# A change to a kernel

A Trainium2 kernel in raw Bass. Each change is traced through the code before it is run; then its result is given, and at the end why.

## The inputs

From the reference program:

~~~python
D_MODEL = 2048
BATCH = 1
SEQ = 256
DEPTH = 1
CHUNK = 64
N_MIXERS = 2
N_RWKV = (DEPTH + N_MIXERS - 1) // N_MIXERS
N_MAMBA = DEPTH // N_MIXERS
RWKV_HEAD = 64
RWKV_HEADS = D_MODEL // RWKV_HEAD
LORA_DECAY = 96
LORA_ICLR = 96
LORA_VALUE = 64
LORA_GATE = 256
GN_EPS = 64e-5
SSM_INNER = 2 * D_MODEL
SSM_HEAD = 64
SSM_HEADS = SSM_INNER // SSM_HEAD
SSM_GROUPS = 8
SSM_HPG = SSM_HEADS // SSM_GROUPS
SSM_STATE = 128
SSM_CONV = 4
SSM_BC = SSM_GROUPS * SSM_STATE
SSM_CONV_DIM = SSM_INNER + 2 * SSM_BC
SSM_PROJ = SSM_INNER + SSM_CONV_DIM + SSM_HEADS
FFN_HIDDEN = 5504
FFN_CONV = 3
RMS_EPS = 1e-6
N_MOD = 6
ATTN_WIDTH = D_MODEL // 2
HEAD_DIM = 64
N_Q_HEADS = ATTN_WIDTH // HEAD_DIM
N_KV_HEADS = 2
GROUP = N_Q_HEADS // N_KV_HEADS
KV_WIDTH = N_KV_HEADS * HEAD_DIM
WINDOW = 128
BLOCK = 128
RNN_WIDTH = D_MODEL - ATTN_WIDTH
RNN_HEAD_DIM = 128
N_RNN_HEADS = RNN_WIDTH // RNN_HEAD_DIM
MIX_WIDTH = ATTN_WIDTH + RNN_WIDTH
D_FF = 4 * D_MODEL
EPS = 1e-6
def setup_inputs(seed=0):
    out = dict(first_inputs(seed))
    for name, value in second_inputs(seed + 1).items():
        if name != "x":
            out[name + "_2"] = value
    return out
def setup_inputs(seed=0):
    import zlib
    import numpy as np
    out = dict(_drawn_inputs(seed))
    spreads = {}
    factors = {'rwkv_w1': 3.418,
     'rwkv_w2': 3.391,
     'rwkv_a0': 2.79,
     'rwkv_ln_b': 8.0,
     'ffn_conv_b': 8.0,
     'rnn_lb_logits_2': 8.0,
     'rnn_norm_gain_2': 2.827,
     'attn_sinks_2': 2.728,
     'attn_out_gain_2': 3.177}
    for name, (base, spread) in spreads.items():
        noise = np.random.default_rng([zlib.crc32(name.encode()), seed]).standard_normal(out[name].shape)
        drawn = base * np.exp(spread * noise) if base else spread * noise
        out[name] = jnp.asarray(drawn.astype(out[name].dtype))
    for name, factor in factors.items():
        out[name] = (out[name] * factor).astype(out[name].dtype)
    return out
~~~

## The kernel

This version passes the check below. Parts that the changes do not touch are left out, as marked.

~~~python
from contextlib import ExitStack
import numpy as np
import concourse.bass as bass
from concourse import mybir
ALU = mybir.AluOpType
ACT = mybir.ActivationFunctionType
AX = mybir.AxisListType.X
F32 = mybir.dt.float32
FR = mybir.dt.float32r
U32 = mybir.dt.uint32
P = 128
T = 256
# ... lines 13 to 34 left out
    at, out = 0, {}
# ... lines 36 to 45 left out
class Steps:
    def __init__(self, sem, names):
        self.sem, self.n = sem, len(names)
        self.place = {name: i + 1 for i, name in enumerate(names)}
    def __call__(self, b, name):
        return self.sem, b * self.n + self.place[name]
def weave(*streams):
    streams = [x for x in streams if x is not None]
    while streams:
        for x in list(streams):
            if next(x, "end") == "end":
                streams.remove(x)
# ... lines 58 to 66 left out
def two_blocks(nc, A):
    ctx = ExitStack()
    with ctx:
        def sem(name):
            return ctx.enter_context(nc.semaphore("s_" + name))
        def sb(stack, name, shape, dt=F32):
            return stack.enter_context(nc.sbuf_tensor(name, shape, dt))
# ... lines 74 to 130 left out
        end_r = len(stream)
# ... lines 132 to 135 left out
        end_f = len(stream)
        stream += flat(g_p)
        end_p = len(stream)
# ... lines 139 to 141 left out
        end_m = len(stream)
# ... lines 143 to 149 left out
        s_sc, s_bt, s_ga, s_gb = sem("sc"), sem("bt"), sem("ga"), sem("gb")
        s_sq, s_sqmm, s_ms, s_rt, s_rst = sem("sq"), sem("sqmm"), sem("ms"), sem("rt"), sem("rst")
# ... lines 152 to 154 left out
        s_rm, s_xn, s_pm, s_pg = sem("rm"), sem("xn"), sem("pm"), sem("pg")
        s_utz, s_ut, s_cv, s_cv1, s_cv2, s_sl, s_gv = (
            sem("utz"), sem("ut"), sem("cv"), sem("cv1"), sem("cv2"), sem("sl"), sem("gv"))
        s_fh, s_fl = sem("fh"), sem("fl")
        s_y0, s_y1, s_y2 = sem("y0"), sem("y1"), sem("y2")
        s_m64, s_lw0, s_lw1, s_z0 = sem("m64"), sem("lw0"), sem("lw1"), sem("z0")
        s_bi, s_kdd, s_kz, s_kd, s_vtp, s_vt, s_mk, s_am0 = (
# ... lines 162 to 177 stand in the diff
                   + "sq0 sq1 sq2 rt0 sq3 rt1 rt2 rt3".split())
        gV = Steps(sem("gV"), "lb0 lb2 lb3 lbr lb4 lb5 ff ky cs fc d0 d1 d2 d3 s0 p0 s1 p1".split()
                   + [x for n in range(1, 8) for x in ([f"s{n + 1}", f"p{n + 1}"] if n < 7 else [])
                      + [f"L{n}_{g}" for g in range(4)]]
                   + "rs0 rs1 rs2 rc0 om0 rs3 rc1 om1 rc2 om2 rc3 om3".split())
        hP = [Steps(sem(f"hP{k}"), "sc0 tr0 av0 sc1 tr1 av1".split()) for k in range(3)]
        hA = [Steps(sem(f"hA{k}"), "ex0 pr0 pt0 ex1 pr1 pt1 at".split()) for k in range(3)]
        hV = [Steps(sem(f"hV{k}"), "ss0 mx0 nm0 dn0 rc0 ss1 mx1 nm1 dn1 rc1".split()) for k in range(3)]
# ... lines 186 to 198 left out
        BT = sb(ctx, "BT", [P, 96])
        SC = sb(ctx, "SC", [P, 16])
        GA = sb(ctx, "GA", [P, 16])
        GB = sb(ctx, "GB", [P, 16])
        OMKA = sb(ctx, "OMKA", [P, 16])
        STA = sb(ctx, "STA", [P, T])
        RST = sb(ctx, "RST", [P, T])
# ... lines 206 to 212 stand in the diff
            if tag in "ab":
                ACC[tag] = sb(stack, f"ACC{tag}", [P, 2, 1024])
        def weight_rings(stack, tag):
# ... lines 216 to 221 left out
        SG = sb(st_a, "SG", [P, 2, T])
# ... lines 223 to 235 left out
        st_s = ExitStack()
        W2 = sb(st_s, "W2", [96, 256])
        A2 = sb(st_s, "A2", [96, 256])
        G2 = sb(st_s, "G2", [P, 2, 256])
# ... lines 240 to 258 stand in the diff
        Y1, Y2 = (z[:, 0:2, :].rearrange("p i t -> p (i t)") for z in (MX, XX))
        Y1i, Y2i = (z.rearrange("p (i t) -> p i t", i=2) for z in (Y1, Y2))
        st_b = ExitStack()
# ... lines 262 to 306 left out
        ident, ones, blk = cst("ident"), cst("ones"), cst("blk")
        lmask, istack, gmask = cst("lmask"), cst("istack"), cst("gmask")
        cwo, cbo = VOFF["ffn_conv_w"][0], VOFF["ffn_conv_b"][0]
        def b2(x):
            return x[:, :].rearrange("p (i t) -> p i t", i=2)
        def b4(x):
            return x[:, :].rearrange("p (m n) -> p m n", m=4)
        def b8(x):
            return x[:, :].rearrange("p (g t) -> p g t", g=8)
# ... lines 316 to 339 left out
        def barrier(e, tally, counted=True):
            if counted:
                e.drain().then_inc(s_bar, 1)
            e.wait_ge(s_bar, 4 * tally.up("bar"))
# ... lines 344 to 382 left out
        A_READ = {"z": (aA, "s1"), "a": (aA, "a1"), "n": (aV, "max"), "bt0": (aA, "bkt0"), "bt1": (aA, "bkt1"),
                  "g0": (aV, "gm0"), "g1": (aV, "gm1"), "g2": (aV, "gm2"), "g3": (aV, "gm3"), "bb": (aV, "bo"),
                  "bv": (aA, "uv1")}
        def a_bank(b, name):
            return banks[6 + (11 * b + A_USES.index(name)) % 2]
        def a_before(b, name):
            u = 11 * b + A_USES.index(name) - 2
            if u < 0:
# ... lines 391 to 397 stand in the diff
        def g_bank(name):
            return banks[6 + G_USES.index(name) % 2]
        def g_read(name):
# ... lines 401 to 404 left out
        head_streams = [((0, 3, 6), 0), ((1, 4, 7), 2), ((2, 5), 4)]
        at_done = {}
        for k, (tiles, base) in enumerate(head_streams):
# ... lines 408 to 414 stand in the diff
        for (a, a_end), (f1, f2) in zip(thirds, g_f):
# ... lines 416 to 422 stand in the diff
        for i, item in enumerate(stream):
            seen[i % RAWN] += 16 * len(item["parts"])
            landed.append((s_raw[i % RAWN], seen[i % RAWN]))
        def sync_program(sp):
            for i, item in enumerate(stream):
                slot = i % RAWN
                for tag, lo, hi, bar in ring_of:
# ... lines 430 to 442 left out
        def tensor_program(pe):
            tally = Tally()
# ... lines 445 to 472 left out
            def gemm(gm, acts, ready, limit):
                for g, chunks in enumerate(gm.groups):
                    nt = n_tiles(gm, g)
                    for ch in chunks:
# ... lines 477 to 480 left out
                        for kk_, k in enumerate(ch["ks"]):
                            if g == 0:
                                pe.wait_ge(*ready(k))
                            for t in range(nt):
# ... lines 485 to 488 left out
                                bank = banks[i % 7]
# ... lines 490 to 497 left out
            def stage_a(b):
                s, j0 = sets[b % 3], 2 * b
                AR, BKT, BO = s["AR"], s["BKT"], s["BO"]
                def take(name):
                    before = a_before(b, name)
                    if before:
                        pe.wait_ge(*before)
                    return a_bank(b, name)
                pe.wait_ge(s_lw0, 32 * b + 32)
                bank = take("z")
# ... lines 508 to 511 left out
                bank = take("a")
# ... lines 513 to 515 left out
                mm.then_inc(aP.sem, 1)
                yield
                yield
                pe.wait_ge(*aA(b, "sq"))
                pe.matmul(take("n")[:, :], blk, kp[:, :], start=True, stop=True).then_inc(aP.sem, 1)
# ... lines 521 to 526 left out
                pe.wait_ge(*aV(b, "bk"))
                for gg in range(2):
                    bank = take(f"bt{gg}")
                    for m in range(4):
# ... lines 531 to 545 stand in the diff
                bank = take("bv")
                for g in range(4):
                    mm = pe.transpose(bank[:, g * P:(g + 1) * P],
                                      HV[:, j0 + g // 2, 1 + P * (g % 2):1 + P * (g % 2) + P], ident)
                mm.then_inc(aP.sem, 1)
# ... lines 551 to 625 stand in the diff
                    if c < 3:
# ... lines 627 to 660 stand in the diff
                yield
            def heads(k):
# ... lines 663 to 692 left out
            def hgrn():
                def take(name):
                    before = g_before(name)
                    if before:
                        pe.wait_ge(*before)
                    return g_bank(name)
# ... lines 699 to 701 left out
                for g4 in range(4):
                    bank = take(f"it{g4}")
# ... lines 704 to 711 left out
                for g4 in range(4):
                    bank = take(f"d{g4}")
# ... lines 714 to 722 left out
                for li, h in levels:
# ... lines 724 to 727 left out
                    if li == 0:
                        ev = DE[:, 0, :].rearrange("p (b t) -> p b t", t=2 * h)
                        for g4 in range(2):
                            bank = take(f"L0_{g4}")
# ... lines 732 to 737 left out
                    else:
                        part = DE[:, li % 2, :].rearrange("p (g t) -> p g t", t=P)
                        for g4 in range(4):
                            bank = take(f"L{li}_{g4}")
# ... lines 742 to 783 left out
            barrier(pe, tally)
            walk(0)
# ... lines 786 to 792 stand in the diff
                weave(stage_t(r), stage_s(r - 1) if r else None, stage_a(r + 1) if r < 7 else None)
            weave(stage_s(7))
            barrier(pe, tally)
# ... lines 796 to 805 left out
            barrier(pe, tally)
            rms("p", ND)
            gemm(g_p, xc, lambda k: (s_xl, split_at["p"] + k + 1), g_p.end)
            barrier(pe, tally)
# ... lines 810 to 827 left out
        def scalar_program(act):
            tally = Tally()
# ... lines 830 to 891 left out
            def stage_a(b):
                s, j0 = sets[b % 3], 2 * b
                BKT, UV = s["BKT"], s["UV"]
# ... lines 895 to 901 left out
                act.wait_ge(*aP(b, "a"))
# ... lines 903 to 905 left out
                a.then_inc(aA.sem, 1)
                yield
                act.wait_ge(*aV(b, "kk"))
                act.activation(kp[:, :], kk[:, :], ACT.Square).then_inc(aA.sem, 1)
                yield
                act.wait_ge(*aV(b, "cum"))
                act.activation(pp[:, :], cum[:, :], ACT.Exp, scale=-KAPPA).then_inc(aA.sem, 1)
                yield
                act.wait_ge(*aG(b, "pm"))
                act.activation(pm[:, :], pm[:, :], ACT.Exp, scale=-KAPPA).then_inc(aA.sem, 1)
                act.activation(cum[:, :], cum[:, :], ACT.Exp, scale=KAPPA).then_inc(aA.sem, 1)
                act.wait_ge(*aV(b, "max"))
                act.activation(kp[:, :], kp[:, :], ACT.Sqrt).then_inc(aA.sem, 1)
                yield
                yield
# ... lines 921 to 931 stand in the diff
                for gg in range(2):
# ... lines 933 to 968 stand in the diff
                for c in range(4):
                    u0 = 64 if c % 2 == 0 else 0
# ... lines 971 to 984 stand in the diff
                yield
                act.wait_ge(*sV(b, "var"))
                act.activation(Y2, Y2, ACT.Sqrt).then_inc(sA.sem, 1)
                yield
                act.wait_ge(*sV(b, "nrm"))
                for i in range(2):
                    a = act.activation(Y1i[:, i, :], Y1i[:, i, :], ACT.Identity, scale=vec("rwkv_ln_w", j0 + i, 1),
                                       bias=vec("rwkv_ln_b", j0 + i, 1))
                a.then_inc(sA.sem, 1)
                yield
                yield
# ... lines 996 to 1096 left out
            barrier(act, tally)
# ... lines 1098 to 1100 left out
                    walk(j // 5)
                xa_hi("r", j)
            gemm(g_r, g_v.end, evac_to(to_r), mix_hook("k"))
# ... lines 1104 to 1113 stand in the diff
            for j in range(ND):
                act.activation(XB[:, j, 0:T], R[:, j, :], ACT.Copy).then_inc(s_xh, 1)
            gemm(g_o, lim, evac_to(to_r))
            rms("o", [R[:, j, :] for j in range(ND)], lambda j: (s_ev, g_o.tile_end))
# ... lines 1118 to 1206 left out
        def vector_program(dve):
            tally = Tally()
# ... lines 1209 to 1335 left out
            def split_all(stage, dst):
                for j in range(ND):
                    dve.wait_ge(s_xh, split_at[stage] + j + 1)
                    dve.tensor_tensor(dst(j)[:, T:2 * T], R[:, j, :], dst(j)[:, 0:T].bitcast(F32),
# ... lines 1340 to 1346 stand in the diff
                for i in range(2):
                    d = dve.tensor_scalar(b2(kk)[:, i, :], K[:, j0 + i, :], vec("rwkv_k_k", j0 + i, 1), None,
                                          ALU.mult)
                d.then_inc(aV.sem, 1)
                dve.wait_ge(*aA(b, "s1"))
                dve.tensor_tensor_scan(cum[:, :], M64[:, :], sig[:, :], 0.0, ALU.mult, ALU.add).then_inc(aV.sem, 1)
                yield
                yield
                dve.wait_ge(*aP(b, "n"))
                dve.tensor_scalar(kp[:, :], a_bank(b, "n")[:, :], 1e-24, None, ALU.max).then_inc(aV.sem, 1)
# ... lines 1357 to 1364 stand in the diff
                dve.tensor_tensor(AR[:, :, 64:128], R[:, j0:j0 + 2, :].rearrange("p i (c t) -> p (i c) t", c=4),
                                  b8(pp), ALU.mult).then_inc(aV.sem, 1)
                yield
                dve.wait_ge(*aA(b, "rt"))
                dve.reciprocal(kp[:, :], kp[:, :]).then_inc(aV.sem, 1)
                dve.wait_ge(*aV(b, "rec"))
                dve.tensor_tensor(kk[:, :], kk[:, :], kp[:, :], ALU.mult).then_inc(aV.sem, 1)
                yield
                dve.wait_ge(*aA(b, "a1"))
                dve.wait_ge(*aV(b, "kkn"))
                for i in range(2):
                    d = dve.tensor_scalar(b2(kp)[:, i, :], b2(a_)[:, i, :], vec("rwkv_k_a", j0 + i, 1),
                                          OMKA[:, j0 + i:j0 + i + 1], ALU.mult, ALU.add)
                d.then_inc(aV.sem, 1)
                dve.wait_ge(*aA(b, "pm"))
                dve.scalar_tensor_tensor(out=AR[:, :, 0:64], in0=b8(kk), scalar=-1.0, in1=b8(pm), op0=ALU.mult,
                                         op1=ALU.mult).then_inc(aV.sem, 1)
                yield
# ... lines 1383 to 1390 stand in the diff
                yield
                for i in range(2):
                    d = dve.scalar_tensor_tensor(out=b2(BO)[:, i, :], in0=R[:, j0 + i, :],
                                                 scalar=vec("rwkv_r_k", j0 + i, 1), in1=b2(kp)[:, i, :],
# ... lines 1395 to 1434 stand in the diff
                    u1 = u0 + 64
# ... lines 1436 to 1467 stand in the diff
                dve.wait_ge(*sV(b, "rec"))
                dve.tensor_tensor(Y1, Y1, Y2, ALU.mult).then_inc(sV.sem, 1)
                yield
# ... lines 1471 to 1477 stand in the diff
                bank = banks[2 * k]
                for n, tile in enumerate(tiles):
                    for hp in range(2):
# ... lines 1481 to 1488 left out
                        dve.scalar_tensor_tensor(out=SS[:, s, 128:384], in0=bank[:, 128:384], scalar=0.125,
                                                 in1=BI[:, hq, :], op0=ALU.mult,
                                                 op1=ALU.add).then_inc(hV[k].sem, 1)
# ... lines 1492 to 1626 left out
            barrier(dve, tally)
# ... lines 1628 to 1633 left out
                if j:
                    xa_lo("r", j - 1)
            gemm(g_r, g_v.end, evac_to(to_r), mix_hook("k"))
# ... lines 1637 to 1643 stand in the diff
            for r in range(8):
                weave(stage_t(r), stage_s(r - 1) if r else None, stage_a(r + 1) if r < 7 else None)
            weave(stage_s(7))
            barrier(dve, tally)
# ... lines 1648 to 1652 left out
            dve.tensor_scalar(GA[:, :], MOD[:, 64:80], 1.0, None, ALU.add).then_inc(s_ga, 1)
# ... lines 1654 to 1732 left out
        def gpsimd_program(pool):
            tally = Tally()
# ... lines 1735 to 1748 left out
            def residual(stage):
                pool.wait_ge(s_rst, rms_no[stage] + 1)
                for j in range(ND):
                    if j % 3 != 2:
                        u = mx_at[stage] + j
                        pool.wait_ge(*mx_done[u - 4])
                        pool.tensor_tensor(MX[:, u % 4, :], R[:, j, :], RST[:, :], ALU.mult).then_inc(s_rm, 1)
            def stage_a(b):
                j0, UV = 2 * b, sets[b % 3]["UV"]
                yield
                if b < 7:
                    pool.wait_ge(*aP(b, "a"))
                    load_wa(b + 1)
                yield
                pool.wait_ge(*aV(b, "cum"))
                pool.tensor_tensor(pm[:, :], cum[:, :], sig[:, :], ALU.subtract).then_inc(aG.sem, 1)
                yield
                yield
                yield
                pool.wait_ge(*aV(b, "kkn"))
                pool.wait_ge(*aA(b, "a1"))
                pool.tensor_tensor(sig[:, :], kk[:, :], a_[:, :], ALU.mult).then_inc(aG.sem, 1)
                yield
                pool.wait_ge(*aV(b, "kp"))
                pool.tensor_tensor(b2(kp), K[:, j0:j0 + 2, :], b2(kp), ALU.mult).then_inc(aG.sem, 1)
# ... lines 1774 to 1781 stand in the diff
                pool.memset(UV[64:128, :, 0, :], 0.0).then_inc(aG.sem, 1)
                pool.wait_ge(*aG(b, "zu0"))
                pool.memset(UV[0:64, :, 1, :], 0.0).then_inc(aG.sem, 1)
                yield
                yield
            def stage_s(b):
                for _ in range(13):
                    yield
                if b < 7:
                    pool.wait_ge(*sP(b, "g"))
                    load_g(b + 1)
                for _ in range(4):
                    yield
# ... lines 1795 to 1801 left out
            barrier(pool, tally)
            for stage in ("r", "k", "v"):
                for j in range(ND):
                    shifted(stage, j)
            barrier(pool, tally)
# ... lines 1807 to 1819 stand in the diff
            weave(stage_s(7))
            barrier(pool, tally)
# ... lines 1822 to 1824 left out
            barrier(pool, tally)
            barrier(pool, tally)
# ... lines 1827 to 1834 left out
            barrier(pool, tally)
# ... lines 1836 to 1850 left out
        at, n = COFF[name]
# ... lines 1852 to 1861 left out
    for lv in range(6):
# ... lines 1863 to 1908 left out
~~~

## The check

Each version is built for the chip and then run in the instruction-level simulator with its race detector on. The run must end, and the outputs must be finite and agree with the reference within bounds. A version can fail by a data race, a semaphore race, a deadlock, NaN or inf, wrong values, a read of memory that it has not written, or a refusal by the build. The simulator fills memory that was never written with NaN and refuses most reads of bytes that still belong to an earlier tile.

## Change 1, to the kernel above

~~~diff
--- before.py
+++ after.py
@@ -162,16 +162,14 @@
             sem("bi"), sem("kdd"), sem("kz"), sem("kd"), sem("vtp"), sem("vt"), sem("mk"), sem("am0"))
         s_out, s_pn = sem("out"), sem("pn")
         aP = Steps(sem("aP"), "z a n bt0 bt1 g0 g1 g2 g3 bb bv".split())
-        aA = Steps(sem("aA"), "s1 a1 sq pp pm cu rt bkd1 bkt0 bkt1 uv1".split())
+        aA = Steps(sem("aA"), "s1 a1 sq pp pm cu rt bkt0 bkt1 uv1".split())
         aV = Steps(sem("aV"), "kk cum max ar1 rec kkn kp ar0 bk1 bk bo1 gm0 gm1 gm2 gm3 bo".split())
         aG = Steps(sem("aG"), "pm ka kp zu0 zu".split())
         tP = Steps(sem("tP"), [f"{x}{lv}" for lv in range(6) for x in "wtq" if x != "t" or 0 < lv < 5])
-        tA = Steps(sem("tA"), ["ad"] + [f"{x}{lv}" for lv in range(6) for x in ("wd", "qd")])
         tV = Steps(sem("tV"), [f"{x}{lv}" for lv in range(6) for x in "wtq" if x != "t" or lv < 5])
         sP = Steps(sem("sP"), "u0 t0 s0 y0 u1 t1 s1 y1 u2 t2 s2 y2 u3 t3 y3 g m1 m2".split())
         sA = Steps(sem("sA"), "r0 r1 r2 r3 y1 sq rt ln".split())
-        sV = Steps(sem("sV"), ("u0 stt0 sd0 st0 u1 stt1 sd1 st1 u2 stt2 sd2 st2 u3 "
-                               "mean var rec nrm add out").split())
+        sV = Steps(sem("sV"), "u0 st0 u1 stt1 st1 u2 stt2 st2 u3 mean var rec nrm add out".split())
         gP = Steps(sem("gP"), [f"it{g}" for g in range(4)] + [f"d{g}" for g in range(4)] + ["L0_0", "L0_1"]
                    + [f"L{n}_{g}" for n in range(1, 8) for g in range(4)] + "o0 o1 n0 o2 n1 o3 n2 n3".split())
         gA = Steps(sem("gA"), "lb f q g ln it0 it1 it2 it3 p0 p1 L0_0 L0_1 p2 p3 p4 p5 p6 p7".split()
@@ -206,7 +204,10 @@
         MX = sb(ctx, "MX", [P, 4, T])
         XX = sb(ctx, "XX", [P, 3, T])
         R = sb(ctx, "R", [P, ND, T])
-        banks = [ctx.enter_context(nc.psum_tensor(f"ps{i}", [P, 512], F32)) for i in range(8)]
+        pair_wt = ctx.enter_context(nc.psum_tensor("ps01", [P, 2, 512], F32))
+        pair_q = ctx.enter_context(nc.psum_tensor("ps23", [P, 2, 512], F32))
+        banks = [pair_wt[:, 0, :], pair_wt[:, 1, :], pair_q[:, 0, :], pair_q[:, 1, :]]
+        banks += [ctx.enter_context(nc.psum_tensor(f"ps{i}", [P, 512], F32)) for i in range(4, 8)]
         RAW, ACC, WH, WL = {}, {}, {}, {}
         def raw_ring(stack, tag):
             RAW[tag] = sb(stack, f"RAW{tag}", [P, RAWN, 2048])
@@ -240,19 +241,14 @@
         M64 = sb(st_s, "M64", [P, 512])
         sig, cum, pm, pp, a_, kk, kp = [sb(st_s, f"b{i}", [P, 512]) for i in range(7)]
         BK = sb(st_s, "BK", [P, 8, 128])
-        BKD = sb(st_s, "BKD", [P, 8, 2, 128])
-        AD = sb(st_s, "AD", [P, 8, 128])
         TS = sb(st_s, "TS", [P, 8, 64])
-        QS = sb(st_s, "QS", [P, 8, 64])
         WS = sb(st_s, "WS", [P, 8, 64])
-        WD = sb(st_s, "WD", [P, 8, 128])
+        QSS = [sb(st_s, f"QS{q}", [P, 8, 64]) for q in range(2)]
         ST = sb(st_s, "ST", [P, 2, 64])
         STT = sb(st_s, "STT", [P, 2, 64])
-        SD = sb(st_s, "SD", [P, 2, 128])
         sets = [{n: sb(st_s, f"{n}{q}", shape) for n, shape in (
             ("AR", [P, 8, 128]), ("GM", [P, 16, 128]), ("BKT", [P, 8, 128]), ("UV", [P, 4, 2, 128]),
-            ("BO", [P, 512]), ("DM", [P, 8, 2]), ("DC", [P, 8]))} for q in range(3)]
-        QDS = [sb(st_s, f"QD{q}", [P, 8, 128]) for q in range(2)]
+            ("BO", [P, 512]), ("DC", [P, 8]))} for q in range(3)]
         st_s.close()
         st_a.close()
         RS = RST[:, :].rearrange("p (m n) -> p m n", m=4)
@@ -391,7 +387,18 @@
                 return None
             steps, step = A_READ[A_USES[u % 11]]
             return steps(u // 11, step)
-        U_BANK, T_BANK, S_BANK = (4, 5, 4, 5), (5, 4, 5, 4), (4, 5, 4, None)
+        Y_BANK, U_BANK = banks[4], banks[5]
+        QUADRANTS = ([q for j in range(4) for q in ((j, 0), (4 + j, 64))]
+                     + [q for j in range(4) for q in ((4 + j, 0), (j, 64))])
+        def pair_at(pair, m, u0):
+            return pair[u0:u0 + 64, m // 4, 64 * (m % 4):64 * (m % 4) + 64]
+        def pair_all(pair):
+            return pair[:, :, 0:256].rearrange("p k (m t) -> p k m t", m=4)
+        def two4(x):
+            return x[:, :, :].rearrange("p (k m) t -> p k m t", k=2)
+        def gm_index(m, u0):
+            par = 0 if u0 else 1
+            return 2 * (4 * (m // 4) + 2 * (m // 2 % 2) + par) + m % 2
         levels = list(enumerate((128,) + LEVELS))
         G_USES = ([f"it{g}" for g in range(4)] + [f"d{g}" for g in range(4)] + ["L0_0", "L0_1"]
                   + [f"L{n}_{g}" for n in range(1, 8) for g in range(4)])
@@ -408,7 +415,6 @@
             for n, tile in enumerate(tiles):
                 at_done[tile] = hA[k](n, "at")
         bkv = BK[:, :, :].rearrange("p (g c) (s n) -> p g (c s) n", c=2, s=2)
-        adv = AD[:, :, :].rearrange("p (g h) n -> p g h n", h=2)
         QR, FR_, IR, GR = (PJ[:, 10 + 8 * n:18 + 8 * n, :] for n in range(4))
         de1 = DE[:, 1, :].rearrange("p (j t) -> p j t", j=8)
         f_uses = []
@@ -416,7 +422,7 @@
             for g, chunks in enumerate(f1.groups):
                 i0 = a + 2 * g
                 f_uses.append((i0, min(2, a_end - i0)))
-        ring_of = [("a", 0, end_r, 0), ("b", end_r, end_f, 4), ("c", end_f, end_p, 5), ("d", end_p, end_m, 7)]
+        ring_of = [("a", 0, end_r, 0), ("b", end_r, end_f, 3), ("c", end_f, end_p, 4), ("d", end_p, end_m, 6)]
         def tag_of(i):
             return next(tag for tag, lo, hi, _ in ring_of if lo <= i < hi)
         landed, seen = [], [0] * RAWN
@@ -531,15 +537,16 @@
                         mm = pe.transpose(bank[:, m * P:(m + 1) * P], BK[:, 4 * gg + m, :], ident)
                     mm.then_inc(aP.sem, 1)
                 yield
-                pe.wait_ge(*aA(b, "bkd1"))
                 pe.wait_ge(*aV(b, "ar0"))
-                for gg in range(4):
-                    bank = take(f"g{gg}")
+                for gg in range(2):
+                    bank = [take(f"g{2 * gg + h}") for h in range(2)]
                     for m in range(4):
-                        g, h = 2 * gg + m // 2, m % 2
-                        mm = pe.matmul(bank[:, m * P:(m + 1) * P], BKD[:, g, h, :], AR[:, g, :], start=True,
-                                       stop=True)
-                    mm.then_inc(aP.sem, 1)
+                        for h in range(2):
+                            o = slice(64 * h, 64 * h + 64)
+                            mm = pe.matmul(bank[h][:, m * P:(m + 1) * P], BK[o, 4 * gg + m, :], AR[o, 4 * gg + m, :],
+                                           start=True, stop=True)
+                            if m == 3:
+                                mm.then_inc(aP.sem, 1)
                     yield
                 pe.wait_ge(*aV(b, "bo1"))
                 pe.matmul(take("bb")[:, :], blk, BO[:, :], start=True, stop=True).then_inc(aP.sem, 1)
@@ -551,75 +558,71 @@
                 yield
                 yield
             def stage_t(b):
-                QD = QDS[b % 2]
-                yield
-                pe.wait_ge(*tA(b, "ad"))
+                GM, QS = sets[b % 3]["GM"], QSS[b % 2]
+                yield
+                pe.wait_ge(*aV(b, "gm3"))
+                if b:
+                    pe.wait_ge(*tV(b - 1, "q5"))
                 for lv in range(6):
                     if lv:
                         pe.wait_ge(*tV(b, f"t{lv - 1}"))
-                    elif b:
-                        pe.wait_ge(*tV(b - 1, "w5"))
-                    for m in range(8):
-                        mm = pe.matmul(banks[0][:, m * 64:(m + 1) * 64], AD[:, m, :],
-                                       istack if lv == 0 else TS[:, m, :], start=True, stop=True)
+                    for m, u0 in QUADRANTS:
+                        rows = slice(u0, u0 + 64)
+                        mm = pe.matmul(pair_at(pair_wt, m, u0), GM[rows, gm_index(m, u0), 0:64],
+                                       istack[rows, :] if lv == 0 else TS[rows, m, :], start=True, stop=True)
                     mm.then_inc(tP.sem, 1)
                     yield
-                    if 0 < lv < 5:
-                        pe.wait_ge(*tV(b, f"w{lv}"))
-                        pe.wait_ge(*tA(b, f"qd{lv - 1}"))
-                        for m in range(8):
-                            mm = pe.matmul(banks[1][:, m * 64:(m + 1) * 64], QD[:, m, :], WS[:, m, :],
-                                           start=True, stop=True)
-                        mm.then_inc(tP.sem, 1)
-                        yield
-                    pe.wait_ge(*tA(b, f"wd{lv}"))
+                    pe.wait_ge(*tV(b, f"w{lv}"))
                     if lv:
                         pe.wait_ge(*tV(b, f"q{lv - 1}"))
-                    elif b:
-                        pe.wait_ge(*tV(b - 1, "q5"))
-                    for m in range(8):
-                        mm = pe.matmul(banks[2][:, m * 64:(m + 1) * 64], WD[:, m, :],
-                                       istack if lv == 0 else QS[:, m, :], start=True, stop=True)
+                    if 0 < lv < 5:
+                        for m, u0 in QUADRANTS:
+                            rows = slice(u0, u0 + 64)
+                            mm = pe.matmul(pair_at(pair_wt, m, u0), QS[rows, m, :], WS[rows, m, :], start=True,
+                                           stop=True)
+                        mm.then_inc(tP.sem, 1)
+                    for m, u0 in QUADRANTS:
+                        rows = slice(u0, u0 + 64)
+                        mm = pe.matmul(pair_at(pair_q, m, u0), WS[rows, m, :],
+                                       istack[rows, :] if lv == 0 else QS[rows, m, :], start=True, stop=True)
                     mm.then_inc(tP.sem, 1)
+                    yield
                     yield
                 yield
             def stage_s(b):
                 s = sets[b % 3]
-                AR, GM, BKT, UV, QD = s["AR"], s["GM"], s["BKT"], s["UV"], QDS[b % 2]
-                yv = banks[3][:, :].rearrange("p (i c t) -> p i c t", i=2, c=4)
+                AR, GM, BKT, UV, QS = s["AR"], s["GM"], s["BKT"], s["UV"], QSS[b % 2]
+                yv = Y_BANK[:, :].rearrange("p (i c t) -> p i c t", i=2, c=4)
                 pe.wait_ge(*aA(b, "uv1"))
                 pe.wait_ge(*aG(b, "zu"))
                 pe.wait_ge(*aV(b, "gm3"))
                 if b:
-                    pe.wait_ge(*sV(b - 1, "var"))
+                    pe.wait_ge(*sV(b - 1, "out"))
                 for c in range(4):
                     par, cp = c % 2, c // 2
                     u0 = 64 if par == 0 else 0
                     u1 = u0 + 64
-                    bu, bt, bs = U_BANK[c], T_BANK[c], S_BANK[c]
                     if c:
-                        pe.wait_ge(*sV(b, f"sd{c - 1}"))
+                        pe.wait_ge(*sV(b, f"st{c - 1}"))
                     for i in range(2):
                         g = i * 4 + c
-                        if c:
-                            pe.matmul(banks[bu][u0:u1, i * P:(i + 1) * P], AR[:, g, 0:64], SD[:, i, :], start=True,
-                                      stop=False, skip_group_check=True)
                         for h in range(2):
-                            mm = pe.matmul(banks[bu][u0:u1, i * P + h * 64:i * P + h * 64 + 64],
-                                           GM[:, 2 * g + h, 0:64], UV[:, 2 * i + cp, par, h * 64:h * 64 + 64],
+                            o, k = i * P + h * 64, slice(64 * h, 64 * h + 64)
+                            if c:
+                                pe.matmul(U_BANK[u0:u1, o:o + 64], AR[k, g, 0:64], ST[k, i, :], start=True, stop=False,
+                                          skip_group_check=True)
+                            mm = pe.matmul(U_BANK[u0:u1, o:o + 64], GM[:, 2 * g + h, 0:64], UV[:, 2 * i + cp, par, k],
                                            start=(c == 0), stop=True, skip_group_check=True)
                     mm.then_inc(sP.sem, 1)
                     yield
                     pe.wait_ge(*sA(b, f"r{c}"))
                     if c == 0:
-                        pe.wait_ge(*tA(b, "qd5"))
-                        if b:
-                            pe.wait_ge(*sV(b - 1, "out"))
+                        pe.wait_ge(*tV(b, "q5"))
                     for i in range(2):
                         for h in range(2):
-                            o = slice(i * P + h * 64, i * P + h * 64 + 64)
-                            mm = pe.matmul(banks[bt][u0:u1, o], QD[:, (i * 2 + cp) * 2 + h, u0:u1],
-                                           RS[:, 2 * i + h, :], start=True, stop=True)
+                            o = 256 + i * P + h * 64
+                            mm = pe.matmul(U_BANK[u0:u1, o:o + 64], QS[u0:u1, (i * 2 + cp) * 2 + h, :],
+                                           RS[u0:u1, 2 * i + h, :], start=True, stop=True)
                     mm.then_inc(sP.sem, 1)
                     yield
                     pe.wait_ge(*sV(b, f"u{c}"))
@@ -627,34 +630,32 @@
                         pe.wait_ge(*aA(b, "bkt1"))
                         for i in range(2):
                             for h in range(2):
-                                mm = pe.matmul(banks[bs][64 * h:64 * h + 64, i * 64:i * 64 + 64],
-                                               BKT[:, 4 * i + c, h * 64:h * 64 + 64],
-                                               UV[:, 2 * i + cp, par, h * 64:h * 64 + 64], start=True, stop=True)
+                                k = slice(64 * h, 64 * h + 64)
+                                mm = pe.matmul(U_BANK[k, i * 64:i * 64 + 64], BKT[:, 4 * i + c, k],
+                                               UV[:, 2 * i + cp, par, k], start=True, stop=True)
                         mm.then_inc(sP.sem, 1)
-                    if c == 0 and b:
-                        pe.wait_ge(*sA(b - 1, "y1"))
                     for i in range(2):
                         g = i * 4 + c
-                        if c:
-                            pe.matmul(yv[:, i, c, :], SD[:, i, :], AR[:, g, 64:128], start=True, stop=False,
-                                      skip_group_check=True)
                         for h in range(2):
-                            mm = pe.matmul(yv[64 * h:64 * h + 64, i, c, :],
-                                           UV[:, 2 * i + cp, par, h * 64:h * 64 + 64], GM[:, 2 * g + h, 64:128],
+                            k = slice(64 * h, 64 * h + 64)
+                            if c:
+                                pe.matmul(yv[k, i, c, :], ST[k, i, :], AR[k, g, 64:128], start=True, stop=False,
+                                          skip_group_check=True)
+                            mm = pe.matmul(yv[k, i, c, :], UV[:, 2 * i + cp, par, k], GM[:, 2 * g + h, 64:128],
                                            start=(c == 0), stop=True, skip_group_check=True)
                     mm.then_inc(sP.sem, 1)
                     yield
                 pe.wait_ge(s_lw1, 16 * b + 16)
                 for i in range(2):
                     for k in range(2):
-                        mm = pe.matmul(banks[5][:, i * T:(i + 1) * T], G2[:, k, i * P:(i + 1) * P], SG[:, k, :],
+                        mm = pe.matmul(U_BANK[:, i * T:(i + 1) * T], G2[:, k, i * P:(i + 1) * P], SG[:, k, :],
                                        start=(k == 0), stop=(k == 1))
                 mm.then_inc(sP.sem, 1)
                 pe.wait_ge(*sA(b, "y1"))
-                pe.matmul(banks[4][:, :], blk, Y1, start=True, stop=True).then_inc(sP.sem, 1)
+                pe.matmul(Y_BANK[:, :], blk, Y1, start=True, stop=True).then_inc(sP.sem, 1)
                 yield
                 pe.wait_ge(*sA(b, "sq"))
-                pe.matmul(banks[4][:, :], blk, Y2, start=True, stop=True).then_inc(sP.sem, 1)
+                pe.matmul(Y_BANK[:, :], blk, Y2, start=True, stop=True).then_inc(sP.sem, 1)
                 yield
                 yield
                 yield
@@ -786,7 +787,6 @@
             walk(2)
             for gm, which in ((g_r, "r"), (g_k, "k"), (g_v, "v")):
                 gemm(gm, xa, lambda k, which=which: (s_xl, split_at[which] + k + 1), g_v.end)
-            barrier(pe, tally)
             barrier(pe, tally)
             weave(stage_a(0))
             for r in range(8):
@@ -921,11 +921,6 @@
                 yield
                 yield
                 yield
-                act.wait_ge(*aV(b, "bk"))
-                if b:
-                    act.wait_ge(*aP(b - 1, "g3"))
-                act.activation(BKD[0:64, :, 0, :], BK[0:64, :, :], ACT.Copy)
-                act.activation(BKD[64:128, :, 1, :], BK[64:128, :, :], ACT.Copy).then_inc(aA.sem, 1)
                 yield
                 if b > 2:
                     act.wait_ge(*sP(b - 3, "y3"))
@@ -933,36 +928,13 @@
                     act.wait_ge(*aP(b, f"bt{gg}"))
                     act.activation(BKT[:, 4 * gg:4 * gg + 4, :], b4(a_bank(b, f"bt{gg}")),
                                    ACT.Copy).then_inc(aA.sem, 1)
-                for _ in range(4):
-                    yield
+                yield
+                yield
                 yield
                 bvv = b4(a_bank(b, "bv"))
                 act.wait_ge(*aP(b, "bv"))
                 act.activation(UV[0:64, :, 0, :], bvv[0:64], ACT.Copy)
                 act.activation(UV[64:128, :, 1, :], bvv[64:128], ACT.Copy).then_inc(aA.sem, 1)
-                yield
-            def stage_t(b):
-                GM, QD = sets[b % 3]["GM"], QDS[b % 2]
-                gv = GM[:, :, :].rearrange("p (g c h) n -> p g c h n", c=2, h=2)
-                act.wait_ge(*aV(b, "gm3"))
-                if b:
-                    act.wait_ge(*tP(b - 1, "w5"))
-                act.activation(adv[64:128, :, :, 64:128], gv[64:128, :, 0, :, 0:64], ACT.Copy)
-                act.activation(adv[0:64, :, :, 0:64], gv[0:64, :, 1, :, 0:64], ACT.Copy).then_inc(tA.sem, 1)
-                yield
-                for lv in range(6):
-                    yield
-                    act.wait_ge(*tV(b, f"w{lv}"))
-                    act.activation(WD[0:64, :, 0:64], WS[0:64, :, :], ACT.Copy)
-                    act.activation(WD[64:128, :, 64:128], WS[64:128, :, :], ACT.Copy).then_inc(tA.sem, 1)
-                    if 0 < lv < 5:
-                        yield
-                    yield
-                    act.wait_ge(*tV(b, f"q{lv}"))
-                    if lv == 0 and b > 1:
-                        act.wait_ge(*sP(b - 2, "y3"))
-                    act.activation(QD[0:64, :, 0:64], QS[0:64, :, :], ACT.Copy)
-                    act.activation(QD[64:128, :, 64:128], QS[64:128, :, :], ACT.Copy).then_inc(tA.sem, 1)
                 yield
             def stage_s(b):
                 j0 = 2 * b
@@ -971,14 +943,14 @@
                     u1 = u0 + 64
                     yield
                     act.wait_ge(*sP(b, f"u{c}"))
-                    act.activation(RS[u0:u1, :, :], banks[U_BANK[c]][u0:u1, 0:256].rearrange(
+                    act.activation(RS[u0:u1, :, :], U_BANK[u0:u1, 0:256].rearrange(
                         "p (m n) -> p m n", m=4), ACT.Copy).then_inc(sA.sem, 1)
                     yield
                     yield
                 act.wait_ge(*sP(b, "y3"))
                 if b:
                     act.wait_ge(*sV(b - 1, "out"))
-                act.activation(Y1, banks[3][:, :], ACT.Copy).then_inc(sA.sem, 1)
+                act.activation(Y1, Y_BANK[:, :], ACT.Copy).then_inc(sA.sem, 1)
                 yield
                 act.wait_ge(*sV(b, "mean"))
                 act.activation(Y2, Y1, ACT.Square).then_inc(sA.sem, 1)
@@ -1104,10 +1076,9 @@
             gemm(g_k, g_v.end, evac_to(to_k), mix_hook("v"))
             gemm(g_v, g_v.end, evac_to(to_v))
             barrier(act, tally)
-            barrier(act, tally)
             weave(stage_a(0))
             for r in range(8):
-                weave(stage_t(r), stage_s(r - 1) if r else None, stage_a(r + 1) if r < 7 else None)
+                weave(stage_s(r - 1) if r else None, stage_a(r + 1) if r < 7 else None)
             weave(stage_s(7))
             barrier(act, tally)
             lim = g_f[-1][1].end
@@ -1340,7 +1311,7 @@
                                       ALU.subtract).then_inc(s_xl, 1)
             def stage_a(b):
                 s, j0 = sets[b % 3], 2 * b
-                AR, GM, BO, DM, DC = s["AR"], s["GM"], s["BO"], s["DM"], s["DC"]
+                AR, GM, BO, DC = s["AR"], s["GM"], s["BO"], s["DC"]
                 yield
                 if b:
                     dve.wait_ge(*aV(b - 1, "bo"))
@@ -1357,8 +1328,6 @@
                 yield
                 ends = b8(pp)[:, :, 63:64]
                 dve.wait_ge(*aA(b, "pp"))
-                dve.tensor_tensor(DM[:, :, :], ends.to_broadcast([P, 8, 2]),
-                                  blk[:, None, 0:128:64].to_broadcast([P, 8, 2]), ALU.mult)
                 dve.tensor_copy(DC[:, :, None], ends)
                 if b > 2:
                     dve.wait_ge(*sP(b - 3, "y3"))
@@ -1383,8 +1352,7 @@
                 dve.wait_ge(*aG(b, "ka"))
                 dve.wait_ge(*aA(b, "cu"))
                 if b:
-                    dve.wait_ge(*aA(b - 1, "bkd1"))
-                    dve.wait_ge(*aP(b - 1, "bt1"))
+                    dve.wait_ge(*aP(b - 1, "g3"))
                 dve.tensor_tensor(bkv[:, :, 1:3, :], halves(sig), halves(cum), ALU.mult).then_inc(aV.sem, 1)
                 dve.wait_ge(*aG(b, "kp"))
                 dve.tensor_tensor(bkv[:, :, 0:4:3, :], halves(kp), halves(cum), ALU.mult).then_inc(aV.sem, 1)
@@ -1395,40 +1363,44 @@
                                                  op0=ALU.mult, op1=ALU.mult)
                 d.then_inc(aV.sem, 1)
                 yield
-                for gg in range(4):
-                    yield
-                    dve.wait_ge(*aP(b, f"g{gg}"))
-                    dve.tensor_tensor(GM[:, 4 * gg:4 * gg + 4, :], b4(a_bank(b, f"g{gg}")),
-                                      gmask[:, None, :].to_broadcast([P, 4, 128]), ALU.mult).then_inc(aV.sem, 1)
+                for gg in range(2):
+                    yield
+                    for h in range(2):
+                        dve.wait_ge(*aP(b, f"g{2 * gg + h}"))
+                        dve.tensor_tensor(GM[:, 8 * gg + h:8 * gg + 8:2, :], b4(a_bank(b, f"g{2 * gg + h}")),
+                                          gmask[:, None, :].to_broadcast([P, 4, 128]), ALU.mult).then_inc(aV.sem, 1)
                 yield
                 dve.wait_ge(*aP(b, "bb"))
                 dve.tensor_tensor(b2(BO), b2(a_bank(b, "bb")), HV[:, j0:j0 + 2, 1:T + 1],
                                   ALU.mult).then_inc(aV.sem, 1)
                 yield
             def stage_t(b):
-                wide = istack[:, None, :].to_broadcast([P, 8, 64])
+                QS = QSS[b % 2]
+                wide = istack[:, None, None, :].to_broadcast([P, 2, 4, 64])
                 yield
                 for lv in range(6):
                     yield
-                    mask = lmask[:, 64 * lv:64 * lv + 64]
+                    mask = lmask[:, None, None, 64 * lv:64 * lv + 64].to_broadcast([P, 2, 4, 64])
                     dve.wait_ge(*tP(b, f"w{lv}"))
-                    dve.tensor_tensor(WS[:, :, :], b8(banks[0]), mask[:, None, :].to_broadcast([P, 8, 64]),
-                                      ALU.mult).then_inc(tV.sem, 1)
+                    dve.tensor_tensor(two4(WS), pair_all(pair_wt), mask, ALU.mult).then_inc(tV.sem, 1)
                     if lv == 0:
                         dve.wait_ge(*tV(b, "w0"))
-                        dve.tensor_tensor(TS[:, :, :], WS[:, :, :], wide, ALU.add).then_inc(tV.sem, 1)
-                    elif lv < 5:
-                        yield
+                        dve.tensor_tensor(two4(TS), two4(WS), wide, ALU.add).then_inc(tV.sem, 1)
+                    yield
+                    if 0 < lv < 5:
                         dve.wait_ge(*tP(b, f"t{lv}"))
-                        dve.tensor_tensor(TS[:, :, :], b8(banks[1]), TS[:, :, :], ALU.add).then_inc(tV.sem, 1)
+                        dve.tensor_tensor(two4(TS), pair_all(pair_wt), two4(TS), ALU.add).then_inc(tV.sem, 1)
                     yield
                     dve.wait_ge(*tP(b, f"q{lv}"))
-                    dve.tensor_tensor(QS[:, :, :], b8(banks[2]), QS[:, :, :] if lv else wide,
+                    if lv == 0 and b > 1:
+                        dve.wait_ge(*sP(b - 2, "y3"))
+                    dve.tensor_tensor(two4(QS), pair_all(pair_q), two4(QS) if lv else wide,
                                       ALU.add).then_inc(tV.sem, 1)
                 yield
             def stage_s(b):
                 s, j0 = sets[b % 3], 2 * b
                 UV, BO = s["UV"], s["BO"]
+                sv = U_BANK[:, 0:128].rearrange("p (i n) -> p i n", i=2)
                 for c in range(4):
                     par, cp = c % 2, c // 2
                     u0 = 64 if par == 0 else 0
@@ -1436,32 +1408,27 @@
                     yield
                     yield
                     dve.wait_ge(*sP(b, f"t{c}"))
-                    dve.tensor_copy(UV[u0:u1, cp:4:2, par, :], banks[T_BANK[c]][u0:u1, 0:256].rearrange(
+                    dve.tensor_copy(UV[u0:u1, cp:4:2, par, :], U_BANK[u0:u1, 256:512].rearrange(
                         "p (i n) -> p i n", i=2)).then_inc(sV.sem, 1)
                     yield
                     if c < 3:
                         dec = s["DC"][:, c:8:4, None].to_broadcast([P, 2, 64])
-                        dm = s["DM"][:, c:8:4, :, None].to_broadcast([P, 2, 2, 64])
-                        sv = banks[S_BANK[c]][:, 0:128].rearrange("p (i n) -> p i n", i=2)
                         dve.wait_ge(*sP(b, f"s{c}"))
                         if c:
                             dve.wait_ge(*sV(b, f"st{c - 1}"))
                             dve.tensor_tensor(STT[:, :, :], sv, ST[:, :, :], ALU.add).then_inc(sV.sem, 1)
+                            dve.wait_ge(*sP(b, f"y{c}"))
+                            dve.wait_ge(*sV(b, f"stt{c}"))
+                            dve.tensor_tensor(ST[:, :, :], STT[:, :, :], dec, ALU.mult).then_inc(sV.sem, 1)
                         else:
-                            dve.tensor_copy(STT[:, :, :], sv).then_inc(sV.sem, 1)
-                        dve.wait_ge(*sP(b, f"y{c}"))
-                        dve.wait_ge(*sV(b, f"stt{c}"))
-                        dve.tensor_tensor(SD[:, :, :].rearrange("p i (h n) -> p i h n", h=2),
-                                          STT[:, :, None, :].to_broadcast([P, 2, 2, 64]), dm,
-                                          ALU.mult).then_inc(sV.sem, 1)
-                        dve.tensor_tensor(ST[:, :, :], STT[:, :, :], dec, ALU.mult).then_inc(sV.sem, 1)
+                            dve.tensor_tensor(ST[:, :, :], sv, dec, ALU.mult).then_inc(sV.sem, 1)
                 yield
                 dve.wait_ge(*sP(b, "m1"))
-                dve.scalar_tensor_tensor(out=Y1, in0=banks[4][:, :], scalar=-1.0 / 64, in1=Y1, op0=ALU.mult,
+                dve.scalar_tensor_tensor(out=Y1, in0=Y_BANK[:, :], scalar=-1.0 / 64, in1=Y1, op0=ALU.mult,
                                          op1=ALU.add).then_inc(sV.sem, 1)
                 yield
                 dve.wait_ge(*sP(b, "m2"))
-                dve.tensor_scalar(Y2, banks[4][:, :], 1.0 / 64, 64e-5, ALU.mult, ALU.add).then_inc(sV.sem, 1)
+                dve.tensor_scalar(Y2, Y_BANK[:, :], 1.0 / 64, 64e-5, ALU.mult, ALU.add).then_inc(sV.sem, 1)
                 yield
                 dve.wait_ge(*sA(b, "rt"))
                 dve.reciprocal(Y2, Y2).then_inc(sV.sem, 1)
@@ -1471,7 +1438,7 @@
                 dve.wait_ge(*sA(b, "ln"))
                 dve.tensor_tensor(Y1, Y1, BO[:, :], ALU.add).then_inc(sV.sem, 1)
                 dve.wait_ge(*sV(b, "add"))
-                dve.tensor_tensor(R[:, j0:j0 + 2, :], b2(banks[5]), Y1i, ALU.mult).then_inc(sV.sem, 1)
+                dve.tensor_tensor(R[:, j0:j0 + 2, :], b2(U_BANK), Y1i, ALU.mult).then_inc(sV.sem, 1)
                 yield
             def heads(k):
                 tiles, base = head_streams[k]
@@ -1637,7 +1604,6 @@
             gemm(g_k, g_v.end, evac_to(to_k), mix_hook("v"))
             gemm(g_v, g_v.end, evac_to(to_v))
             ada_finish()
-            barrier(dve, tally)
             barrier(dve, tally)
             dve.wait_ge(s_m64, 16)
             weave(stage_a(0))
@@ -1774,8 +1740,8 @@
                 yield
                 yield
                 yield
-                for _ in range(4):
-                    yield
+                yield
+                yield
                 if b > 2:
                     pool.wait_ge(*sP(b - 3, "y3"))
                 pool.wait_ge(*aG(b, "kp"))
@@ -1807,13 +1773,6 @@
             pool.dma_start(M64[:, :], A["m64"]).then_inc(s_m64, 16)
             load_wa(0)
             load_g(0)
-            pool.memset(BKD[:, :, :, :], 0.0)
-            pool.memset(AD[:, :, :], 0.0)
-            pool.memset(WD[:, :, :], 0.0)
-            pool.memset(QDS[0][:, :, :], 0.0)
-            pool.memset(QDS[1][:, :, :], 0.0)
-            pool.memset(RS, 0.0)
-            barrier(pool, tally)
             weave(stage_a(0))
             for r in range(8):
                 weave(stage_s(r - 1) if r else None, stage_a(r + 1) if r < 7 else None)
~~~

### Trace

1. The hunks, in order.
- Steps: `aA` loses `bkd1`, `tA` goes, `sV` loses `stt0` and `sd*`.
- PSUM: banks 0/1 become `pair_wt`, banks 2/3 become `pair_q`.
- SBUF: `BKD`, `AD`, `WD`, `QDS`, `SD`, `DM` go; `QS` becomes `QSS[2]`.
- New names: `Y_BANK` = bank 4, `U_BANK` = bank 5, `QUADRANTS`, `pair_at`, `gm_index`.
- `adv` goes; `ring_of` barrier numbers 4, 5, 7 become 3, 4, 6.
- PE `stage_a`: g matmuls on 64-row slices of `BK`, `AR`.
- PE `stage_t`: 16 quadrant matmuls per step; w and t share `pair_wt`.
- PE `stage_s`: u, t, s, g in `U_BANK`; y, m1, m2 in `Y_BANK`; `ST[k]` replaces `SD`.
- One barrier goes on PE, ACT, DVE and Pool; ACT loses its `BKD` copies and `stage_t`.
- DVE: strided `GM` writes, new `BK` wait, paired-bank reads, shorter c = 0 state update.
- Pool: memsets go.

2. Counts per block. `aA`: s1 a1 sq pp pm cu rt bkt0 bkt1 uv1 = 10 increments. `aP` g: `m == 3` increments once per h, 2 × 2 = 4. `tP`: w, q per level plus t at levels 1–4 = 16. `tV`: w0 t0 q0, w t q for 1–4, w5 q5. `sV`: c = 0 gives u0 st0; c = 1, 2 give u stt st; c = 3 gives u3. All match the lists. All four engines drop the same barrier, so the ring thresholds fall by one; the sync lines that use them are left out.

3. PE `stage_a` banks. g0 is use 5, g1 use 6: banks 7 and 6 at b = 0. h = 0 (rows 0–63) and h = 1 (rows 64–127) go to different banks. `take` waits for use u − 2: g0 on `bkt0`, g1 on `bkt1`, g2 on `gm0`, g3 on `gm1`. DVE gm0 and gm1 wait only on `aP` g0, g1, so no cycle within the stage. `GM` index `8gg + h + 2m` = 2(4gg + m) + h, the old `2g + h`. `BK` rewrite at b waits `aP(b-1, "g3")`, on the last matmul that reads `BK`. The Trainium skill, TensorE page, states that matmuls end in program order, so bt0, bt1 are covered too.

4. Does sharing `pair_wt` between w and t collide? PE t`lv` waits `tV w{lv}`, the DVE read of w. PE w`lv+1` waits `tV t{lv}`. At lv = 1, `t0` is incremented after DVE's own wait on `w0`. At b > 0, w0 waits `tV(b-1, "q5")`, a count beyond w5. `pair_q` write at lv waits `q{lv-1}`. `WS` rewrite waits `tP w{lv+1}`, counted after PE q`lv`. `QS` rewrite waits `tP q{lv}`; at lv = 0 `sP(b-2, "y3")` covers the t reads of the same `QSS` slot. Each pair is closed by a named wait.

5. `QUADRANTS` coverage. First half: (j, 0) to bank 0 partitions 0–63, (4+j, 64) to bank 1 partitions 64–127. Second half: (4+j, 0), (j, 64). All 8 m × 2 halves are written, columns 0:256 of both banks, exactly what `pair_all` reads. Row tiles 0 and 64 that share a bank write partitions 0–63 and 64–127, different quadrants. `gm_index(5, 64)`: par 0, 2·(4+0+0)+1 = 9; the old `adv` mapping gives g' = 2, c = 0, h = 1, 2·4+1 = 9. They agree.

6. `RS` without its memset. ACT writes `RS[u0:u1]` at `r{c}`, and PE now reads only `RS[u0:u1, 2i+h]` after `sA r{c}`. `ST[k]` is first read at c = 1, after `sV st0` writes all of `ST`. No unwritten read.

7. u matmuls in `stage_s`, accumulation flags. At c = 1, u0 = 0: `AR[k]`·`ST[k]` with start, then the `GM`·`UV` matmul onto the same columns with `start=False`, before the next start clears the bits. Each group closes before the next opens, so sums are right if executed in order.

8. Row tiles in that same sequence. For c = 1, i = 0 the PE issues, all to `U_BANK[0:64]`:
- h = 0: `AR[0:64]`, `ST[0:64]`, K = 64, row tile 0, columns 0:64;
- `GM`, `UV`, K = 128, columns 0:64;
- h = 1: `AR[64:128]`, `ST[64:128]`, K = 64, row tile 64, columns 64:128;
- `GM`, `UV`, K = 128, columns 64:128.
No wait stands between them. Both K = 64 matmuls are 64×64 tiles, from row tiles 0 and 64, into one bank and the same partitions 0–63. The Trainium skill, PSUM page, states that different row tiles cannot access one bank at the same time, that software must synchronise them, and that two such writes into one bank × quadrant raise the collision error. The old code used K = 128 operands `AR[:, g, 0:64]`, `SD[:, i, :]`, so this pair is new. A full-row matmul lies between the two, which may keep them apart in time; whether it counts as ordering, the Trainium skill does not say. The question stays open as a possible bank conflict at b = 0, c = 1.

9. y matmuls. `yv[k]` with `ST[k]`, `AR[k]`: row tile h writes partitions 64h..64h+63, so the two row tiles land in different quadrants of `Y_BANK`. At c = 0 the wait `sV(b-1, "out")` is past mean, var and, through `ln`, ACT's `y1` read. m1 overwrites `Y_BANK` after `sA y1`; m2 after `sq`, which follows `mean`.

10. `U_BANK` reuse. PE t writes 256:512 after `r{c}`. PE s writes 0:128 after `sV u{c}`. DVE reads `sv` after `s{c}`; the next PE write, u`c+1`, waits `st{c}`. During that read PE's `stage_s` writes only `Y_BANK`. The t matmul of c+1 uses the other row tile, behind `st{c}` and `r{c+1}`. The c = 0 write of `ST` waits `s0`, counted after block b−1's y3. Every reuse has its wait.

11. Weave order, round r, PE segments. Stage t: 1 empty, 2 w0, 3 q0, 4 empty, 5 w1, 6 t1 q1, so w`lv` at 2+3lv. DVE: w0/t0 at 3, q0 at 5, w1 at 6, t1 at 7, q1 at 8, 9 w2. PE segment 6 needs DVE q0 (5) and w1 (6, first in the weave). Stage s: PE u, t, s/y at 1–3 and DVE u0 at 3, st0 at 4, meeting PE u1 at 4, issued after the empty t segment. DVE t0 at 3 precedes PE w1 at 5. PE w2 at 8 needs DVE t1 at 7. Part of the `stage_a` yields is left out, so its alignment with the shortened g loop cannot be counted fully; ACT, DVE, PE and Pool each shed two yields at that place, which keeps the relative order.

12. Forecast. Counts, coverage, unwritten reads and buffer reuse all close on printed waits. The one access that no line closes is step 8: row tiles 0 and 64 writing `U_BANK[u0:u1]` in one quadrant with only a full-row matmul between them, first at b = 0, c = 1. The g banks and `QUADRANTS` keep row tiles apart, and this sequence does not. A PSUM bank conflict is the likeliest first failure; a pass follows if the intervening matmul counts as separation.

Verdict before the run: it fails with a data race (chance of passing: 42 in 100).

### Result

The version failed with a data race.

~~~text
PsumBankConflict: PSUM bank conflict (core 0): PE WRITE(ps5) and the earlier PE WRITE(ps5) both use PSUM bank 5, partitions 0-31, and nothing orders them: the earlier instruction is PE instruction #2066 and engine PE is only synchronized with PE instructions through #2060. PSUM collision: two Tensor Engine matmuls from different row tiles (stationary operands at SBUF partitions 0 and 64, tiling mode 64x64) write the same PSUM bank quadrant (partitions 0-63 and 0-63) without ordering. The PE array runs different row tiles of one tiling mode concurrently; on trn2 this is NRT error 1004 (PSUM_COLLISION) at 4 or more fp32 columns per matmul and silently wrong sums at 1-2 columns.
Prior Instruction I-12887 :  PE Matmult wait:S[s_sV]>=2 out=[dt.float32@ps5_set:[[512, 64], [1, 64]]] in=[dt.float32@ST_set:[[128, 64], [1, 64]], dt.float32@AR0_set+128:[[1024, 64], [1, 64]]] start_tensor_calc=True stop_tensor_calc=False tile_size=(64, 64) tile_position=(0, 0) 
Current Instruction I-12889 :  PE Matmult out=[dt.float32@ps5_set+64:[[512, 64], [1, 64]]] in=[dt.float32@ST_set+8192:[[128, 64], [1, 64]], dt.float32@AR0_set+65664:[[1024, 64], [1, 64]]] start_tensor_calc=True stop_tensor_calc=False tile_size=(64, 64) tile_position=(64, 0) 
~~~

## Trying a fix

Step 8 found it: I-12887 is the h = 0 state matmul and I-12889 the h = 1 one, row tiles 0 and 64 on partitions 0-63 of `ps5`. The PE stands synchronized only through #2060. A repair must put a PE wait between the two row tiles.

~~~diff
--- before.py
+++ after.py
@@ -168,5 +168,5 @@
         tP = Steps(sem("tP"), [f"{x}{lv}" for lv in range(6) for x in "wtq" if x != "t" or 0 < lv < 5])
         tV = Steps(sem("tV"), [f"{x}{lv}" for lv in range(6) for x in "wtq" if x != "t" or lv < 5])
-        sP = Steps(sem("sP"), "u0 t0 s0 y0 u1 t1 s1 y1 u2 t2 s2 y2 u3 t3 y3 g m1 m2".split())
+        sP = Steps(sem("sP"), "u0 t0 s0 y0 v1 u1 t1 s1 y1 v2 u2 t2 s2 y2 v3 u3 t3 y3 g m1 m2".split())
         sA = Steps(sem("sA"), "r0 r1 r2 r3 y1 sq rt ln".split())
         sV = Steps(sem("sV"), "u0 st0 u1 stt1 st1 u2 stt2 st2 u3 mean var rec nrm add out".split())
@@ -605,7 +605,9 @@
                     if c:
                         pe.wait_ge(*sV(b, f"st{c - 1}"))
-                    for i in range(2):
-                        g = i * 4 + c
-                        for h in range(2):
+                    for h in range(2):
+                        if c and h:
+                            pe.wait_ge(*sP(b, f"v{c}"))
+                        for i in range(2):
+                            g = i * 4 + c
                             o, k = i * P + h * 64, slice(64 * h, 64 * h + 64)
                             if c:
@@ -614,4 +616,6 @@
                             mm = pe.matmul(U_BANK[u0:u1, o:o + 64], GM[:, 2 * g + h, 0:64], UV[:, 2 * i + cp, par, k],
                                            start=(c == 0), stop=True, skip_group_check=True)
+                        if c and h == 0:
+                            mm.then_inc(sP.sem, 1)
                     mm.then_inc(sP.sem, 1)
                     yield
~~~

With h outermost, both row-tile-0 groups finish before `v{c}` lets row tile 64 start; `t{c}` follows through `u{c}` and `r{c}`. Each start still meets its own add before the next start. `sP` gains exactly three increments, matching `v1 v2 v3`, and the wait follows its own producer. The y tiles keep separate quadrants. Risks are a fault in later blocks, left-out code that counts `sP` directly, or a check on mixed tile modes; a pass is likelier. Chance of passing: 77 in 100.

The patched version passed the check.

The run confirms that the new loop order, the increments and the waits together are sufficient for the check; the patched version was not run on a chip. The patch cures the fault and keeps the 64-row operands. "A repair must put a PE wait between the two row tiles" is too strong: separate banks or quadrants, or full-height operands, would also remove the conflict.

## Why change 1 failed

The rule comes from the Trainium skill, PSUM page: different row tiles of one tiling mode may not write one bank × quadrant without synchronisation, disjoint columns or not. The checker does not count the K = 128 `GM`·`UV` matmul between them as ordering.

The earlier kernel was protected by the full-height operands `AR[:, g, 0:64]` and the block-diagonal `SD[:, i, :]`, which took the whole array height in one matmul.

The PSUM page gives error 1004 for two such writes in flight together at 4 or more columns, and these have 64; whether the intervening matmul keeps the pair apart on silicon was not tried.

The trace in hindsight. Step 8 decided it. Its open doubt is settled for the checker: the full-row matmul is no ordering.

The yield count of step 11 holds: `stage_a` sheds 4 − 2 = 2 yields on each of ACT, PE, DVE and Pool.

Steps 2 (ring thresholds) and 11 (`stage_a` alignment) rested on left-out lines. The patched version leaves those lines as they were and passed. It also leaves the g-bank matmuls of step 3, the `QUADRANTS` matmuls of step 5 and the `yv[k]` form of step 9 as change 1 wrote them, so the check accepts all three in that version.

To carry over. When matmuls use only part of the array's rows, for instance after a full-height matmul on a block-diagonal operand is split, list the operand start partition and the output bank × quadrant of each: two row tiles of one tiling mode writing one bank × quadrant need a wait or an explicit drain between them, or separate banks or quadrants. Disjoint columns, program order and an intervening full-row matmul are not to be relied on.
